# A change to a kernel

A Trainium2 kernel in Tile for eight cores. Each change is traced through the code before it is run; then its result is given, and at the end why.

## The inputs

From the reference program:

~~~python
D_MODEL = 2048
BATCH = 1
SEQ = 256
DEPTH = 1
N_META = 16
HEAD_DIM = 128
Q_BLOCK = 128
ROPE_THETA = 10000.0
EPS = 1e-6
NEG = -1e30
A_HEADS = 8
A_WIDTH = A_HEADS * HEAD_DIM
A_KV_RANK = 512
IDX_HEADS = 16
IDX_DIM = 64
TOPK_MAX = 256
B_HEADS = 8
B_WIDTH = B_HEADS * HEAD_DIM
N_GROUPS = 4
EXPERTS_PER_GROUP = 4
N_EXPERTS = N_GROUPS * EXPERTS_PER_GROUP
TOP_K_IN_GROUP = 2
D_FF_EXPERT = 512
IN_SPLITS = (A_WIDTH, A_KV_RANK, IDX_HEADS * IDX_DIM, IDX_DIM, IDX_HEADS,
             B_WIDTH, B_WIDTH, B_WIDTH, B_HEADS, D_MODEL, D_MODEL)
IN_WIDTH = (A_WIDTH + A_KV_RANK + IDX_HEADS * IDX_DIM + IDX_DIM + IDX_HEADS
            + 3 * B_WIDTH + B_HEADS + 2 * D_MODEL)
kernel_name = 'hybrid_dsa_fox_hier_moe'
_drawn_inputs = setup_float32
def setup_float32(seed: int = 0) -> dict:
    key = jax.random.key(0)
    ks = jax.random.split(key, 24)
    f32 = jnp.float32
    def nrm(k, shape, scale):
        return jax.random.normal(k, shape, f32) * scale
    def gain(k, shape):
        return 1.0 + 0.05 * jax.random.normal(k, shape, f32)
    return {
        'x': nrm(ks[0], (BATCH, SEQ, D_MODEL), 1.0),
        'meta_tokens': nrm(ks[1], (N_META, D_MODEL), 1.0),
        'g_mix': gain(ks[2], (DEPTH, D_MODEL)),
        'w_in': nrm(ks[3], (DEPTH, D_MODEL, IN_WIDTH), D_MODEL ** -0.5),
        'g_kv': gain(ks[4], (DEPTH, A_KV_RANK)),
        'w_kv_up': nrm(ks[5], (DEPTH, A_KV_RANK, 2 * A_WIDTH), A_KV_RANK ** -0.5),
        'g_idx_k': gain(ks[6], (DEPTH, IDX_DIM)),
        'b_f': 3.0 + nrm(ks[7], (DEPTH, B_HEADS), 0.5),
        'w_branch_a': nrm(ks[8], (DEPTH, A_WIDTH, D_MODEL), A_WIDTH ** -0.5),
        'w_branch_b': nrm(ks[9], (DEPTH, B_WIDTH, D_MODEL), B_WIDTH ** -0.5),
        'w_out': nrm(ks[10], (DEPTH, D_MODEL, D_MODEL), D_MODEL ** -0.5),
        'g_ffn': gain(ks[11], (DEPTH, D_MODEL)),
        'w_group': nrm(ks[12], (DEPTH, D_MODEL, N_GROUPS), D_MODEL ** -0.5),
        'b_group': nrm(ks[13], (DEPTH, N_GROUPS), 0.01),
        'w_expert': nrm(ks[14], (DEPTH, D_MODEL, N_EXPERTS), D_MODEL ** -0.5),
        'b_expert': nrm(ks[15], (DEPTH, N_EXPERTS), 0.01),
        'w_gate_e': nrm(ks[16], (DEPTH, N_EXPERTS, D_MODEL, D_FF_EXPERT), D_MODEL ** -0.5),
        'w_up_e': nrm(ks[17], (DEPTH, N_EXPERTS, D_MODEL, D_FF_EXPERT), D_MODEL ** -0.5),
        'w_down_e': nrm(ks[18], (DEPTH, N_EXPERTS, D_FF_EXPERT, D_MODEL), D_FF_EXPERT ** -0.5),
        'g_final': gain(ks[19], (D_MODEL,)),
    }
def setup_float32(seed=0):
    import zlib
    import numpy as np
    out = dict(_drawn_inputs(seed))
    spreads = {}
    factors = {'b_group': 3.516, 'b_expert': 17.9}
    for name, (base, spread) in spreads.items():
        noise = np.random.default_rng([zlib.crc32(name.encode()), seed]).standard_normal(out[name].shape)
        drawn = base * np.exp(spread * noise) if base else spread * noise
        out[name] = __import__('jax').numpy.asarray(drawn.astype(out[name].dtype))
    for name, factor in factors.items():
        out[name] = (out[name] * factor).astype(out[name].dtype)
    return out
def setup_inputs():
    return {k: jnp.asarray(v).astype(jnp.bfloat16) for k, v in setup_float32(0).items()}
~~~

## The kernel

This version passes the check below. Parts that the changes do not touch are left out, as marked.

~~~python
import numpy as np
import ml_dtypes
import concourse.bass as bass
from concourse import mybir
BF = mybir.dt.bfloat16
F32 = mybir.dt.float32
ALU = mybir.AluOpType
ACT = mybir.ActivationFunctionType
AX = mybir.AxisListType
GROUPS = [list(range(8))]
EPS = 1e-6
NEG = -1e30
SH = ("core_a", "core_b", "hbm")
T = 272
NB = 512
CAP = 64
def input_shard_spec():
    return {
        "b_f": (None, SH),
        "w_branch_a": (None, None, SH),
        "w_branch_b": (None, None, SH),
        "w_out": (None, None, SH),
# ... lines 23 to 29 left out
    }
def _positions():
    return np.concatenate([np.arange(16, 272), np.arange(16)])
def _rope(dim):
    half = dim // 2
    inv = 10000.0 ** (-np.arange(half, dtype=np.float64) / half)
    ang = inv[np.arange(128) % half][:, None] * _positions()[None, :]
    return np.cos(ang), np.sin(ang)
def _rot(dim):
    half = dim // 2
    r = np.zeros((128, 128))
    for m in range(128):
        if m % dim < half:
            r[m + half, m] = -1.0
        else:
            r[m - half, m] = 1.0
    return r
def _pack(packs):
    off, o = {}, 0
    for n, a in packs:
        off[n] = (o, a.shape[1])
        o += a.shape[1]
    return np.concatenate([a for _, a in packs], 1), off
def _tables():
    p = np.arange(128)
    ck, sk = _rope(128)
    ci, si = _rope(64)
    up = (p[:, None] <= p[None, :]).astype(np.float64)
# ... lines 58 to 69 left out
def kernel(tc, ins, outs):
    nc = tc.nc
    V, S, G, PE = nc.vector, nc.scalar, nc.gpsimd, nc.tensor
# ... lines 73 to 77 left out
    TOK = [(128, 0), (128, 128), (16, 256)]
    from contextlib import ExitStack
    with ExitStack() as top:
        top.enter_context(tc.manual_schedule())
        main = top.enter_context(tc.sbuf_pool(name="main", bufs=1))
        psum = top.enter_context(tc.psum_pool(name="psum", bufs=8))
        def ps(shape, dt=F32):
            return psum.tile(shape, dt, name="ps", tag="ps")
        def sb(name, shape, dt=F32, **kw):
            return main.tile(shape, dt, name=name, **kw)
        ID = sb("ID", [128, 128], BF)
        C1 = sb("C1", [128, c1n.shape[1]], BF)
        C2 = sb("C2", [128, c2n.shape[1]], BF)
        CF = sb("CF", [128, cfn.shape[1]])
        UP = sb("UP", [128, 256], BF)
        IDF = sb("IDF", [128, 128])
        DUP = sb("DUP", [64, 128], BF)
        RDUP = sb("RDUP", [64, 128], BF)
        KIDX = sb("KIDX", [128, T], BF)
        IOTA = sb("IOTA", [128, 64])
        made = {"one": UP[:, 128:256], "dup": DUP, "rdup": RDUP, "kidx": KIDX, "idf": IDF, "iota": IOTA}
        def c(n, a=0, b=None):
            if n == "up":
                return UP[:, a:128 if b is None else b]
            if n in made:
                return made[n][:, :]
            t, offs = (C1, off1) if n in off1 else (C2, off2)
            o, w = offs[n]
            return t[:, o + a:o + (w if b is None else b)]
        def f(n):
            if n in made:
                return made[n][:, :]
            o, w = foff[n]
            return CF[:, o:o + w]
        EPSC = sb("EPSC", [128, 1])
        G.memset(EPSC[:], EPS)
        S.preload_act_table_set("natural_log_exp_and_others")
        MH = sb("MH", [128, 2])
        G.memset(MH[:], -0.5)
        def rsqrt(dst, src, tmp, scale=1.0, bias=0.0):
            S.activation(tmp, src, ACT.Ln, scale=scale, bias=bias)
            S.activation(dst, tmp, ACT.Exp, scale=-0.5)
        WU0 = sb("WU0", [128, 16, NB], BF)
        XX = sb("XX", [128, 4096 + 16 * T], BF, tag="wu1")
        KV = sb("KV", [65, 2048 + 8 * 260 + 16 * T], BF, tag="wg1")
        WB = sb("WB", [128, 2, 8, 256], BF, tag="WB")
        WBA, WBB = WB[:, 0], WB[:, 1]
        WO = sb("WO", [128, 16, 256], BF)
        WR = sb("WR", [128, 2, 20], BF)
        WRf = sb("WRf", [128, 2, 20])
        XO = sb("XO", [128, 2, 256], BF)
        XOT = sb("XOT", [128, 2, 256], BF)
# ... lines 130 to 133 left out
        GF = sb("GF", [128, 256], BF)
        GL = sb("GL", [128, 256], BF)
        RB = sb("RB", [128, 20], BF)
        gates = [sb(f"gate{b}", [128, 2, 256], BF) for b in range(2)]
        mB = sb("mB", [128, 2, 256])
        X = XX[:, 0:4096].rearrange("p (t d) -> p t d", t=2)
        xT = XX[:, 4096:].rearrange("p (k t) -> p k t", k=16)
        XM = sb("XM", [128, 2048], BF, tag="wvf")
        fb = sb("fb", [128, 2, 8], BF)
        fbG = sb("fbG", [128, 8, 2, 8], BF)
        KO = 2048 + 8 * 260
# ... lines 145 to 155 left out
        DEPTH = 4
        SYNC = mybir.DependencyInfo(mybir.DependencyClass.Sync, mybir.DependencyReason.DATA)
        queue = []
        def small(o, i):
            nc.sync.dma_start(out=o, in_=i)
        def ld(o, i, eng=None, throttle=True):
            d = (eng or nc.sync).dma_start(out=o, in_=i)
            if throttle and len(queue) >= DEPTH:
                tc.add_manual_dep(d.ins, queue[-DEPTH].ins.name, SYNC, reason="pace loads")
            queue.append(d)
        def wload(tile_ap, cols, step):
            src = cols.rearrange("(k p) c -> p k c", p=128)
            n = src.shape[1]
            for k in range(0, n, step):
                ld(tile_ap[:, k:k + step, :], src[:, k:k + step, :])
# ... lines 171 to 195 left out
        WQ = sb("WQ", [128, 4, 16, 128], BF, tag="wd1")
# ... lines 197 to 213 left out
        wvf = sb("wvf", [128, 16, 129], BF, tag="wvf")
# ... lines 215 to 229 left out
        H = [slice(0, 1024), slice(1024, 2048)]
        def squares(eng, src, a, j):
            o = junk[0:src.shape[0], 0 if eng is S else 1, H[a]]
            if eng is S:
                S.activation(o, src, ACT.Square, accum_out=sq[0:src.shape[0], a, j:j + 1])
            else:
                V.scalar_tensor_tensor(o, src, 1.0, src, op0=ALU.mult, op1=ALU.mult, accum_out=sq[0:src.shape[0], a, j:j + 1])
# ... lines 237 to 259 left out
        V.tensor_tensor(ss[:], sq[:, 0, :], sq[:, 1, :], op=ALU.add)
        def project(w, n):
            p = ps([128, n])
            for k in range(16):
                PE.matmul(p[:], w[:, k, :], xT[:, k, 0:n], start=(k == 0), stop=(k == 15))
            return p
        def rope(dst, raw, rot, cos, sin, n, nm):
            p = ps([128, n])
            PE.matmul(p[:], rot, raw[:], start=True, stop=True)
            t1 = sb("t1" + nm, [128, n], BF, tag="t1", bufs=2)
            t2 = sb("t2" + nm, [128, n], BF, tag="t2", bufs=2)
            V.tensor_tensor(t1[:], raw[:], cos, op=ALU.mult)
            V.tensor_tensor(t2[:], p[:], sin, op=ALU.mult)
            V.tensor_tensor(dst[:], t1[:], t2[:], op=ALU.add)
# ... lines 274 to 287 left out
        for i, (n, o) in enumerate(TOK[0:2]):
            PE.matmul(p[:, o:o + n], ss[0:n, i:i + 1].to_broadcast([n, 128]), IDF[0:n, 0:n], start=True, stop=True)
        PE.matmul(p[:, 256:272], ssm[:].to_broadcast([128, 128]), SEL16[:], start=True, stop=True)
        p16 = ps([16, 1])
        PE.matmul(p16[:], SEL16[:], ssm[:], start=True, stop=True)
# ... lines 293 to 304 left out
        wio = sb("wio", [80, 4, 32])
        V.tensor_copy(wio[64:80], wiT[64:80, bass.ds(pidv * 32, 32)].unsqueeze(1).to_broadcast([16, 4, 32]))
        rsqrt(krs[:], krs[:], krs[:])
        rsqrt(rsb[:], p[:], msb[:], 1 / 2048, EPSC[:, 0:1])
# ... lines 309 to 321 left out
        for gh in range(2):
            V.tensor_tensor(prod[:, gh], own[:].rearrange("p (gl j gh) -> p gh gl j", gl=2, j=4, gh=2)[:, gh],
                            f("jm").unsqueeze(1).to_broadcast([128, 2, 4]), op=ALU.mult)
        V.tensor_reduce(wsel[:], prod[:].rearrange("p a b j -> p (a b) j"), axis=AX.X, op=ALU.add)
        p1, p2 = ps([128, T]), ps([128, T])
        PE.matmul(p1[:], DUP[:], kin[:], start=True, stop=True)
        PE.matmul(p2[:], RDUP[:], kin[:], start=True, stop=True)
        kc_i, ks_i, kiR = sb("kc_i", [128, T], BF), sb("ks_i", [128, T], BF), sb("kiR", [128, T], BF)
        V.tensor_tensor(kc_i[:], p1[:], c("ci"), op=ALU.mult)
        V.tensor_tensor(ks_i[:], p2[:], c("si"), op=ALU.mult)
        V.tensor_tensor(kiR[:], kc_i[:], ks_i[:], op=ALU.add)
        V.tensor_scalar(rsq[:], rs3[:, 0:2], 128 ** -0.5, None, op0=ALU.mult)
# ... lines 334 to 336 left out
        with tc.collective(replica_groups=GROUPS, shared_outs=[q_all[:], ckv_all, fbG[:]], sems=3) as cc:
# ... lines 338 to 346 left out
            for k in range(5):
                PE.matmul(pqa[:], wqa[:, k, :], xT[:, k, 0:256], start=(k == 0), stop=False)
            pg4, rl4 = [], []
            for g in range(4):
                e, gl = g // 2, g % 2
                p = ps([128, T])
                for j in range(4):
                    PE.matmul(p[32 * j:32 * j + 32, :], q_all[64 * e:64 * e + 64, gl * 4 + j, :], kiR[64 * e:64 * e + 64, :],
                              start=True, stop=True, tile_position=(64 * e, 32 * j))
                pg4.append(p)
            for g in range(4):
                r = sb("relu", [128, T], BF, bufs=4)
                if g % 2:
                    V.tensor_scalar(r[:], pg4[g][:], 0.0, None, op0=ALU.max)
                else:
                    S.activation(r[:], pg4[g][:], ACT.Relu)
                rl4.append(r)
            csq = sb("csq", [64, T], BF)
            S.activation(csq[:], ckv_send[0:64, :], ACT.Square, scale=512 ** -0.5)
            pcs = ps([65, T])
            PE.matmul(pcs[:], c("one")[0:64, 0:65], csq[:], start=True, stop=True)
            S.activation(ckv_send[64:65, :], pcs[64:65, :], ACT.Copy)
            p_s = ps([128, T])
            for g in range(4):
# ... lines 371 to 377 left out
        for k in range(5, 16):
            PE.matmul(pqa[:], wqa[:, k, :], xT[:, k, 0:256], start=False, stop=(k == 15))
        for r in range(4):
            S.activation(wkvs[0:64, r, 0:256], wkvu[:, r, :], ACT.Copy, scale=gT[0:64, 16 + r:17 + r])
        qa, qaR = sb("qa", [128, 256], BF), sb("qaR", [128, 256], BF)
        S.activation(qa[:], pqa[:], ACT.Copy)
        for r in range(4, 8):
            S.activation(wkvs[0:64, r, 0:256], wkvu[:, r, :], ACT.Copy, scale=gT[0:64, 16 + r:17 + r])
        pc_b = ps([128, T])
        for r in range(8):
            PE.matmul(pc_b[:], E65[:], ckv_all[:, r, :], start=(r == 0), stop=(r == 7))
        pqr = ps([128, 256])
        PE.matmul(pqr[:], c("r128"), qa[:], start=True, stop=True)
        G.tensor_copy(wvf[:, :, 128:129].rearrange("p k o -> p (k o)"),
                      fbG[:].rearrange("p r k h -> p (r k) h")[:, :, bass.ds(pidg, 1)].rearrange("p k o -> p (k o)"))
        rq = sb("rq", [128, 256], BF)
        S.activation(rq[:], pqr[:], ACT.Copy)
        crs, crs3 = sb("crs", [128, T]), sb("crs3", [128, 3])
        rsqrt(crs[:], pc_b[:], crs[:], 1.0, EPSC[:, 0:1])
# ... lines 397 to 405 left out
        for i, (n, o) in enumerate(TOK):
# ... lines 407 to 409 left out
            rsqrt(crs3[0:n, i:i + 1], p[0:n, 128:129], crs3[0:n, i:i + 1], 1.0, EPSC[0:n, 0:1])
            S.activation(va[0:n, i, :], p[0:n, 0:128], ACT.Copy, scale=crs3[0:n, i:i + 1])
        work = [sb(f"work{i}", [128, T]) for i in range(2)]
        m8 = sb("m8", [128, 9, 8])
# ... lines 414 to 428 left out
        for i, (n, o) in enumerate(TOK):
            p = ps([128, 129])
            for k in range(16):
                PE.matmul(p[0:n, :], xT[:, k, o:o + n], wvf[:, k, :], start=(k == 0), stop=(k == 15))
            S.activation(vb[0:n, i, :], p[0:n, 0:128], ACT.Copy, scale=rs3[0:n, i:i + 1])
            S.activation(fl[0:n, i:i + 1], p[0:n, 128:129], ACT.Identity, scale=rs3[0:n, i:i + 1], bias=bfcf[0:n, 0:1])
            if i == 0:
                PE.matmul(pkr[:], c("r128"), ka[:], start=True, stop=True)
                S.activation(rk[:], pkr[:], ACT.Copy)
        t1k, t2k = sb("t1ka", [128, T], BF, tag="t1", bufs=2), sb("t2ka", [128, T], BF, tag="t2", bufs=2)
        for t in range(2):
# ... lines 440 to 455 left out
        qb = sb("qb", [128, 256], BF)
        S.activation(qb[:], pq[:], ACT.Copy)
        pc = ps([128, T])
        parts = [(0, 128, [(0, 128, "up"), (2, 16, "one")]), (128, 128, [(0, 128, "one"), (1, 128, "up"), (2, 16, "one")]),
                 (256, 16, [(2, 16, "up")])]
        for o, w, terms in parts:
            terms = [(a, i, n, m) for i, n, m in terms for a in range(2)]
            for x, (a, i, n, m) in enumerate(terms):
                PE.matmul(pc[:, o:o + w], lh[0:n, a, i:i + 1].to_broadcast([n, 128]), c(m)[0:n, 0:w], start=(x == 0), stop=(x == len(terms) - 1))
        nb = sb("nb", [128, 2, T], tag="nb")
        for t in range(2):
# ... lines 467 to 470 left out
        TILES = [[0, 2], [0, 1, 2]]
        sms, pes = {}, {}
        def exps(srcs, scales, nm):
            mx, sm = sb("mx" + nm, [128, 2]), sb("sm" + nm, [128, 2])
            pe = [sb("pe" + nm, [128, T], BF, bufs=2) for t in range(2)]
            for t in range(2):
                V.tensor_reduce(mx[:, t:t + 1], srcs[t], axis=AX.X, op=ALU.max, negate=True)
                if scales is not None:
                    V.tensor_tensor(mx[:, t:t + 1], mx[:, t:t + 1], scales[:, t:t + 1], op=ALU.mult)
                S.activation(pe[t][:], srcs[t], ACT.Exp, bias=mx[:, t:t + 1], scale=1.0 if scales is None else scales[:, t:t + 1],
                             accum_out=sm[:, t:t + 1])
            return pe, sm
        def norm(pe, sm, t):
            V.reciprocal(sm[:, t:t + 1], sm[:, t:t + 1])
            V.tensor_scalar(pe[t][:], pe[t][:], sm[:, t:t + 1], None, op0=ALU.mult)
        def flip(pe, nm, t):
            pT = sb("pT" + nm, [128, 3, 128], BF, bufs=2)
            pt = ps([128, 3, 128], BF)
            for i in TILES[t]:
                n, o = TOK[i]
                PE.transpose(pt[0:n, i, :], pe[t][:, o:o + n], ID[:])
            V.tensor_copy(pT[:, 0:t + 1, :], pt[:, 0:t + 1, :])
            V.tensor_copy(pT[0:16, 2, :], pt[0:16, 2, :])
            return pT
        def values(dst, v, pT, t):
            py = ps([128, 128])
            for a, i in enumerate(TILES[t]):
                n = TOK[i][0]
                PE.matmul(py[:], v[0:n, i, :], pT[0:n, i, :], start=(a == 0), stop=(i == TILES[t][-1]))
            S.activation(dst[:, t * 128:(t + 1) * 128], py[:], ACT.Copy)
        def gate(b, t):
            p = ps([128, 256])
            for k in range(16):
                PE.matmul(p[:], GAB[:, b, k, t * 128:(t + 1) * 128], xT[:, k, 0:256], start=(k == 0), stop=(k == 15))
            return b, t, p
        def gate_out(b, t, p):
            gp = sb("gp", [128, 256], bufs=2)
            V.tensor_tensor(gp[:], p[:], rsb[:, 0:256], op=ALU.mult)
            S.activation(gates[b][:, t, :], gp[:], ACT.Tanh, scale=0.5)
        GAB = sb("GAB", [128, 2, 16, 256], BF, tag="wd0")
# ... lines 511 to 532 left out
        for t in range(2):
            PE.matmul(pA[t][:], qaR[:, t * 128:(t + 1) * 128], kaR[:], start=True, stop=False)
            for j in range(4):
                PE.matmul(pA[t][32 * j:32 * j + 32, :], ID[0:32, 0:32], mk[:, 4 * t + j, :], start=False, stop=True, tile_position=(0, 32 * j))
        peA, smA = exps([a[:] for a in pA], rsq, "A")
        g00 = gate(0, 0)
# ... lines 539 to 560 left out
        gate_out(*gate(1, 1))
        mG = sb("mG", [128, 8, 2, 256], BF, tag="wd0")
        m_send = sb("m_send", [128, 2, 256], BF)
        mA = sb("mA", [128, 2, 256], tag="nb")
        for t in range(2):
            p = ps([128, 256])
            for h in range(8):
                PE.matmul(p[:], WBA[:, h, t * 128:(t + 1) * 128], yaG[:, h, :], start=(h == 0), stop=(h == 7))
            V.scalar_tensor_tensor(mA[:, t, :], gates[0][:, t, :], 1.0, p[:], op0=ALU.add, op1=ALU.mult)
        for t in range(2):
            p = ps([128, 256])
            for h in range(8):
                PE.matmul(p[:], WBB[:, h, t * 128:(t + 1) * 128], ybG[:, h, :], start=(h == 0), stop=(h == 7))
            V.scalar_tensor_tensor(mB[:, t, :], gates[1][:, t, :], 1.0, p[:], op0=ALU.add, op1=ALU.mult)
            V.tensor_tensor(m_send[:, t, :], mA[:, t, :], mB[:, t, :], op=ALU.add)
        WG1 = sb("WG1", [128, 16, NB], BF, tag="wg1")
        WU1 = sb("WU1", [128, 16, NB], BF, tag="wu1")
        WG, WU = [WG0, WG1], [WU0, WU1]
        wload(WG1[:], ins["w_gate_e"][0, 1], 2)
        wload(WU1[:], ins["w_up_e"][0, 1], 2)
        WD1 = sb("WD1", [128, 4, 2048], BF, tag="wd1")
        wds = [ins["w_down_e"][0, e].rearrange("(k p) c -> p k c", p=128) for e in range(2)]
        for k in range(4):
            ld(WD1[:, k, :], wds[1][:, k, :])
        with tc.collective(replica_groups=GROUPS, shared_outs=[mG[:]], sems=2) as cc:
            for t in range(2):
                i0 = cc.remote_dma_broadcast_einops(mG[:, :, t, :], m_send[:, t, :], remote_sem=cc.sems[t], repeat="R p q -> S p R q")
            for t in range(2):
                cc.wait_inc(cc.sems[t], i0, acquire=[mG[:, :, t, :]])
        for d in range(2):
            p = ps([128, 256], BF)
            for t in range(2):
                PE.transpose(p[:, t * 128:(t + 1) * 128], XO[:, t, d * 128:(d + 1) * 128], ID[:])
            S.activation(XOT[:, d, :], p[:], ACT.Copy)
        V.tensor_copy(GFf[:], GFc[:])
        for d in range(2):
            V.tensor_scalar(WRf[:, d, :], WR[:, d, :], GFf[:, d:d + 1], None, op0=ALU.mult)
        hT = main.tile([128, 2, 256], F32, name="hT")
        u_send = main.tile([128, 2, 256], BF, name="u_send")
        rl_send = main.tile([128, 2, 21], F32, name="rl_send")
        hsq = main.tile([128, 2, 256], F32, name="hsq", tag="wckv")
        uG = main.tile([128, 8, 2, 256], BF, name="uG", tag="WO")
        rlG = main.tile([128, 8, 42], F32, name="rlG")
        po = [ps([128, 256]) for d in range(2)]
        for a in range(2):
            for d in range(2):
                for r in range(8):
                    PE.matmul(po[d][:], WO[:, 2 * r + a, d * 128:(d + 1) * 128], mG[:, r, a, :], start=(a == 0 and r == 0), stop=(a == 1 and r == 7))
        WD0 = main.tile([128, 4, 2048], BF, name="WD0", tag="wd0")
        WD = [WD0, WD1]
        for k in range(4):
            ld(WD0[:, k, :], wds[0][:, k, :])
        for d in range(2):
            V.scalar_tensor_tensor(hT[:, d, :], po[d][:], 0.5, XOT[:, d, :], op0=ALU.mult, op1=ALU.add)
            S.activation(hsq[:, d, :], hT[:, d, :], ACT.Square)
        p = ps([128, 2, 21])
        for t in range(2):
            ts = slice(t * 128, t * 128 + 128)
            for d in range(2):
                PE.matmul(p[:, t, 0:20], hT[:, d, ts], WRf[:, d, :], start=(d == 0), stop=(d == 1))
        for t in range(2):
            ts = slice(t * 128, t * 128 + 128)
            for d in range(2):
                PE.matmul(p[:, t, 20:21], hsq[:, d, ts], ONE1[:], start=(d == 0), stop=(d == 1))
        V.tensor_copy(rl_send[:], p[:])
        for t in range(2):
            pu = ps([128, 2, 128])
# ... lines 628 to 633 left out
        with tc.collective(replica_groups=GROUPS, shared_outs=[uG[:], rlG[:]], sems=2) as cc:
# ... lines 635 to 638 left out
            rl = main.tile([128, 2, 21], F32, name="rl")
            V.tensor_reduce(rl[:].rearrange("p t c -> p (t c)"), rlG[:].rearrange("p r c -> p c r"), axis=AX.X, op=ALU.add)
            rs2 = main.tile([128, 2], F32, name="rs2")
# ... lines 642 to 644 left out
        lgt = main.tile([128, 2, 20], F32, name="lgt")
        for t in range(2):
            V.scalar_tensor_tensor(lgt[:, t, :], rl[:, t, 0:20], rs2[:, t:t + 1], RB[:], op0=ALU.mult, op1=ALU.add)
        gm = main.tile([128, 2], F32, name="gm")
        V.tensor_reduce(gm[:], lgt[:, :, 0:4], axis=AX.X, op=ALU.max)
        gd = main.tile([128, 2, 4], F32, name="gd")
        V.tensor_tensor(gd[:], lgt[:, :, 0:4], gm[:].unsqueeze(2).to_broadcast([128, 2, 4]), op=ALU.subtract)
        gneg = main.tile([128, 2, 4], F32, name="gneg")
        V.tensor_scalar(gneg[:], gd[:], 0.0, NEG, op0=ALU.is_lt, op1=ALU.mult)
        em = main.tile([128, 2, 16], F32, name="em")
        e8 = main.tile([128, 2, 8], F32, name="e8")
        mskb = main.tile([128, 2, 16], BF, name="mskb")
        ew = main.tile([128, 2, 16], F32, name="ew")
        den = main.tile([128, 2], F32, name="den")
        V.tensor_tensor(em[:].rearrange("p t (g e) -> p (t g) e", g=4), lgt[:, :, 4:20].rearrange("p t (g e) -> p t g e", g=4),
                        gneg[:].rearrange("p t g -> p (t g)").unsqueeze(2).to_broadcast([128, 8, 4]), op=ALU.add)
        for t in range(2):
            V.max(e8[:, t, :], em[:, t, :])
        V.tensor_tensor(mskb[:], em[:], e8[:, :, 1:2].to_broadcast([128, 2, 16]), op=ALU.is_ge)
        vv = main.tile([128, 2, 16], F32, name="vv")
        for t in range(2):
            p = ps([128, 16])
            if t == 1:
                PE.matmul(p[:], c("one"), mskb[:, 0, :], start=True, stop=False)
            PE.matmul(p[:], c("up", 0, 128), mskb[:, t, :], start=(t == 0), stop=True)
            V.tensor_tensor(vv[:, t, :], p[:], mskb[:, t, :], op=ALU.mult)
        pn = ps([128, 16])
        for t in range(2):
            PE.matmul(pn[:], c("one"), mskb[:, t, :], start=(t == 0), stop=(t == 1))
        for i in range(4):
            p = ps([128, 512])
            PE.matmul(p[:], WU0[:, 0, 0:128], WU0[:, 0, 0:512], start=True, stop=True)
        vo = main.tile([128, 2, 2], F32, name="vo")
        V.tensor_copy(vo[:], vv[:, :, bass.ds(pidv * 2, 2)])
        D = main.tile([128, 2, 2, 64], BF, name="D")
        for t in range(2):
            for e in range(2):
                V.tensor_scalar(D[:, t, e, :], f("iota"), vo[:, t, e:e + 1], rs2[:, t:t + 1], op0=ALU.is_equal, op1=ALU.mult)
        xg = main.tile([128, 16, 128], BF, name="xg", tag="tyaG")
        for b in range(4):
# ... lines 685 to 690 left out
            if b % 2:
                V.tensor_copy(xg[:, b * 4:b * 4 + 4, :], p[:])
            else:
                S.activation(xg[:, b * 4:b * 4 + 4, :], p[:], ACT.Copy)
        fullest = main.tile([128, 1], mybir.dt.int32, name="fullest")
        V.tensor_reduce(fullest[:], pn[:], axis=AX.X, op=ALU.max)
        ge = main.tile([128, 2, 4], F32, name="ge")
        S.activation(ge[:], gd[:], ACT.Exp)
        gs = main.tile([128, 2], F32, name="gs")
        V.tensor_reduce(gs[:], ge[:], axis=AX.X, op=ALU.add)
        V.tensor_tensor(ew[:], em[:], e8[:, :, 0:1].to_broadcast([128, 2, 16]), op=ALU.subtract)
        S.activation(ew[:], ew[:], ACT.Exp)
        V.tensor_tensor(ew[:], ew[:], mskb[:], op=ALU.mult)
        V.tensor_reduce(den[:], ew[:], axis=AX.X, op=ALU.add)
        V.tensor_tensor(den[:], den[:], gs[:], op=ALU.mult)
        V.reciprocal(den[:], den[:])
        gt = main.tile([128, 2, 16], BF, name="gt")
        for t in range(2):
            V.tensor_scalar(gt[:, t, :], ew[:, t, :], den[:, t:t + 1], 0.5, op0=ALU.mult, op1=ALU.mult)
        GR = main.tile([128, 8, 256], BF, name="GR", tag="tybG")
        mx16 = main.tile([128, 2, 2, 16, 64], BF, name="mx16", tag="WB")
        for i, src, eng in ((0, mskb, G), (1, gt, V)):
            eng.tensor_copy(mx16[:, i].rearrange("p t e s -> p (t e) s"),
                          src[:].rearrange("p t e -> p (t e)").unsqueeze(2).to_broadcast([128, 32, 64]))
        py = [ps([128, 512]) for _ in range(4)]
        act = [main.tile([128, 4, 64], BF, name=f"act{e}") for e in range(2)]
        mx8 = mx16[:].rearrange("p i t (r e) s -> p i t r (e s)", e=2)
        def combiner(r):
            mr, gr = [mx8[:, 0, t, r] for t in range(2)], [mx8[:, 1, t, r] for t in range(2)]
            p = ps([128, 2, 256])
            PE.matmul(p[:, 0, :], mr[0], c("up", 0, 256), start=True, stop=False)
            PE.matmul(p[:, 0, 128:256], mr[1], c("up", 0, 128), start=False, stop=True)
            for t in range(2):
                PE.matmul(p[:, 1, t * 128:(t + 1) * 128], gr[t], ID[:], start=True, stop=True)
            g2 = main.tile([128, 256], F32, name="g2", tag="gp", bufs=2)
            S.activation(g2[:], p[:, 1, :], ACT.Copy)
            V.scalar_tensor_tensor(GR[:, r, :], p[:, 0, :], f("slot"), g2[:], op0=ALU.is_equal, op1=ALU.mult)
        for e in range(2):
            pg, pu2 = ps([128, 4, 64]), ps([128, 4, 64])
            for w, p in ((WG[e], pg), (WU[e], pu2)):
                for ft in range(4):
                    if e == 1 and ((p is pg and ft > 0) or (p is pu2 and ft < 3)):
                        combiner(ft - 1 if p is pg else 3 + ft)
                    for k in range(16):
                        PE.matmul(p[:, ft, :], w[:, k, ft * 128:(ft + 1) * 128], xg[:, k, e * 64:(e + 1) * 64],
                                  start=(k == 0), stop=(k == 15))
            th = main.tile([128, 4, 64], F32, name="th", tag="lg", bufs=2)
            S.activation(th[:], pg[:], ACT.Tanh, scale=0.5)
            V.scalar_tensor_tensor(th[:], th[:], 1.0, pg[:], op0=ALU.add, op1=ALU.mult)
            V.tensor_tensor(act[e][:], th[:], pu2[:], op=ALU.mult)
            if e == 1:
                for r in range(6, 8):
                    combiner(r)
        ys = main.tile([128, 8, 256], BF, name="ys", tag="wvf")
        for e in (1, 0):
            for ft in range(4):
                for n in range(4):
                    PE.matmul(py[n][64 * e:64 * e + 64, :], act[e][:, ft, :], WD[e][:, ft, n * 512:(n + 1) * 512],
                              start=(ft == 0), stop=(ft == 3), tile_position=(0, 64 * e))
        for n in range(4):
            dst = ys[:, 2 * n:2 * n + 2, :].rearrange("p s c -> p (s c)")
            if n % 2:
                V.tensor_copy(dst, py[n][:])
            else:
                S.activation(dst, py[n][:], ACT.Copy)
        sl2 = main.tile([128, 1], F32, name="sl2")
        def further():
            V.tensor_scalar(vo[:], vo[:], -float(CAP), None, op0=ALU.add)
            V.tensor_scalar(sl2[:], sl2[:], float(CAP), None, op0=ALU.add)
            D2 = main.tile([128, 2, 2, 64], BF, name="D2", tag="D2")
            for t in range(2):
                for e in range(2):
                    V.tensor_scalar(D2[:, t, e, :], f("iota"), vo[:, t, e:e + 1], rs2[:, t:t + 1], op0=ALU.is_equal, op1=ALU.mult)
            xg2 = main.tile([128, 16, 128], BF, name="xg2", tag="tyaG")
            for b in range(4):
                p = ps([128, 4, 128])
                for i in range(4):
                    k = b * 4 + i
                    for t in range(2):
                        PE.matmul(p[:, i, :], uG[:, k // 2, t, (k % 2) * 128:(k % 2) * 128 + 128], D2[:, t].rearrange("p e s -> p (e s)"),
                                  start=(t == 0), stop=(t == 1))
                V.tensor_copy(xg2[:, b * 4:b * 4 + 4, :], p[:])
            pg, pu2 = ps([128, 512]), ps([128, 512])
            for w, p in ((WG, pg), (WU, pu2)):
                for e in range(2):
                    for k in range(16):
                        PE.matmul(p[64 * e:64 * e + 64, :], xg2[:, k, e * 64:(e + 1) * 64], w[e][:, k, :],
                                  start=(k == 0), stop=(k == 15), tile_position=(0, 64 * e))
            th2 = main.tile([128, 512], F32, name="th2", tag="nb")
            aa = main.tile([128, 2, 512], BF, name="aa", tag="wkw")
            a2, a2T = aa[:, 0], aa[:, 1].rearrange("p (f s) -> p f s", f=4)
            S.activation(th2[:], pg[:], ACT.Tanh, scale=0.5)
            V.scalar_tensor_tensor(th2[:], th2[:], 1.0, pg[:], op0=ALU.add, op1=ALU.mult)
            V.tensor_tensor(a2, th2[:], pu2[:], op=ALU.mult)
            p = ps([128, 4, 128], BF)
            for ft in range(4):
                PE.transpose(p[:, ft, :], a2[:, ft * 128:(ft + 1) * 128], ID[:])
            V.tensor_copy(a2T, p[:])
            ys2 = main.tile([128, 8, 256], BF, name="ys2", tag="tyaG")
            for n in range(4):
                p = ps([128, 512])
                for e in range(2):
                    for ft in range(4):
                        PE.matmul(p[64 * e:64 * e + 64, :], a2T[:, ft, 64 * e:64 * e + 64], WD[e][:, ft, n * 512:(n + 1) * 512],
                                  start=(ft == 0), stop=(ft == 3), tile_position=(0, 64 * e))
                V.tensor_copy(ys2[:, 2 * n:2 * n + 2, :].rearrange("p s c -> p (s c)"), p[:])
            yR2 = main.tile([128, 8, 256], BF, name="yR2")
            with tc.collective(replica_groups=GROUPS, shared_outs=[yR2[:]], sems=1) as cc:
                i0 = cc.remote_dma_broadcast_einops(yR2[:], ys2[:], remote_sem=cc.sems[0], rearrange="R p S c -> S p R c")
                cc.wait_inc(cc.sems[0], i0, acquire=[yR2[:]])
            ph = [ps([128, 256]) for t in range(2)]
            for r in range(8):
                p1, p2 = ps([128, 256]), ps([128, 256])
                PE.matmul(p1[:], mx8[:, 0, 0, r], c("up", 0, 256), start=True, stop=False)
                PE.matmul(p1[:, 128:256], mx8[:, 0, 1, r], c("up", 0, 128), start=False, stop=True)
                for t in range(2):
                    PE.matmul(p2[:, t * 128:(t + 1) * 128], mx8[:, 1, t, r], ID[:], start=True, stop=True)
                g2 = main.tile([128, 256], F32, name="g2", tag="gp", bufs=2)
                V.tensor_copy(g2[:], p2[:])
                gr2 = main.tile([128, 256], BF, name="gr2", tag="gr2")
                V.scalar_tensor_tensor(gr2[:], p1[:], sl2[:, 0:1], g2[:], op0=ALU.is_equal, op1=ALU.mult)
                for d in range(2):
                    PE.matmul(ph[d][:], yR2[:, r, d * 128:(d + 1) * 128], gr2[:], start=(r == 0), stop=(r == 7))
            for d in range(2):
                V.tensor_tensor(hT[:, d, :], hT[:, d, :], ph[d][:], op=ALU.add)
        most = nc.values_load(fullest[0:1, 0:1], min_val=0, max_val=256)
        with tc.If(most > CAP):
            V.tensor_copy(sl2[:], f("slot"))
            with tc.For_i(0, 256 // CAP - 1):
                further()
        pf = [[ps([128, 128]) for d in range(2)] for t in range(2)]
        for t in range(2):
            for d in range(2):
                PE.matmul(pf[t][d][:], hT[:, d, t * 128:(t + 1) * 128], IDF[:], start=True, stop=False)
        for i in range(2):
            p = ps([128, 512])
            PE.matmul(p[:], WD0[:, 0, 0:128], WD0[:, 0, 0:512], start=True, stop=True)
        yR = main.tile([128, 8, 256], BF, name="yR", tag="yR")
        with tc.collective(replica_groups=GROUPS, shared_outs=[yR[:]], sems=1) as cc:
            i0 = cc.remote_dma_broadcast_einops(yR[:], ys[:], remote_sem=cc.sems[0], rearrange="R p S c -> S p R c")
            cc.wait_inc(cc.sems[0], i0, acquire=[yR[:]])
        o_send = main.tile([128, 2, 256], BF, name="o_send")
        OO = main.tile([128, 2, 8, 256], BF, name="OO", tag="wg0")
        s_send = main.tile([128, 2, 2], F32, name="s_send")
        sG = main.tile([128, 2, 16], F32, name="sG")
        of = main.tile([128, 2, 8, 256], BF, name="of", tag="wg1")
        sf = main.tile([128, 2], F32, name="sf")
        for t in range(2):
            for d in range(2):
                for r in range(8):
                    PE.matmul(pf[t][d][:], GR[:, r, t * 128:(t + 1) * 128], yR[:, r, d * 128:(d + 1) * 128], start=False, stop=(r == 7))
            for d in range(2):
                cs = slice(d * 128, d * 128 + 128)
                V.tensor_tensor(o_send[:, t, cs], pf[t][d][:], GL[:, cs], op=ALU.mult)
                S.activation(hsq[:, 0, 0:128], pf[t][1 - d][:], ACT.Square, accum_out=s_send[:, t, 1 - d:2 - d])
        with tc.collective(replica_groups=GROUPS, shared_outs=[OO[:], sG[:]], sems=4) as cc:
            for t in range(2):
                i1 = cc.remote_dma_broadcast_einops(sG[:, t], s_send[:, t, :], remote_sem=cc.sems[2 + t], repeat="R p q -> S p (R q)")
                i0 = cc.remote_dma_broadcast_einops(OO[:, t], o_send[:, t, :], remote_sem=cc.sems[t], repeat="R p q -> S p R q")
            for t in range(2):
                cc.wait_inc(cc.sems[2 + t], i1, acquire=[sG[:, t]])
                V.tensor_reduce(sf[:, t:t + 1], sG[:, t], axis=AX.X, op=ALU.add)
                V.tensor_scalar(sf[:, t:t + 1], sf[:, t:t + 1], 1 / 2048, EPS, op0=ALU.mult, op1=ALU.add)
                G.tensor_tensor(sf[:, t:t + 1], sf[:, t:t + 1], MH[:, 0:1], op=ALU.pow)
                cc.wait_inc(cc.sems[t], i0, acquire=[OO[:, t]])
                V.tensor_scalar(of[:, t, 0:4], OO[:, t, 0:4, :], sf[:, t:t + 1], None, op0=ALU.mult)
                S.activation(of[:, t, 6:8], OO[:, t, 6:8, :], ACT.Copy, scale=sf[:, t:t + 1])
                V.tensor_scalar(of[:, t, 4:6], OO[:, t, 4:6, :], sf[:, t:t + 1], None, op0=ALU.mult)
                for q in range(2):
                    nc.sync.dma_start(out=out[0, t * 128:(t + 1) * 128, q * 1024:(q + 1) * 1024],
                                      in_=of[:, t, q * 4:q * 4 + 4].rearrange("p r c -> p (r c)"))
~~~

## The check

Each version is built for the chip and then run in the instruction-level simulator with its race detector on. The run must end, and the outputs must be finite and agree with the reference within bounds. A version can fail by a data race, a semaphore race, a deadlock, NaN or inf, wrong values, a read of memory that it has not written, or a refusal by the build. The simulator fills memory that was never written with NaN and refuses most reads of bytes that still belong to an earlier tile. Tile gives a tile its slot at its first write; tiles of one tag take their slots in the order in which the code first writes them, while other ready work may be reordered; a deadlock over slots is found when the kernel is built.

## Change 1, to the kernel above

~~~diff
--- before.py
+++ after.py
@@ -578,10 +578,10 @@
         WG, WU = [WG0, WG1], [WU0, WU1]
         wload(WG1[:], ins["w_gate_e"][0, 1], 2)
         wload(WU1[:], ins["w_up_e"][0, 1], 2)
-        WD1 = sb("WD1", [128, 4, 2048], BF, tag="wd1")
+        WD0 = sb("WD0", [128, 4, 2048], BF, tag="wd1")
         wds = [ins["w_down_e"][0, e].rearrange("(k p) c -> p k c", p=128) for e in range(2)]
         for k in range(4):
-            ld(WD1[:, k, :], wds[1][:, k, :])
+            ld(WD0[:, :, k * 512:(k + 1) * 512], wds[0][:, :, k * 512:(k + 1) * 512])
         with tc.collective(replica_groups=GROUPS, shared_outs=[mG[:]], sems=2) as cc:
             for t in range(2):
                 i0 = cc.remote_dma_broadcast_einops(mG[:, :, t, :], m_send[:, t, :], remote_sem=cc.sems[t], repeat="R p q -> S p R q")
@@ -606,10 +606,10 @@
             for d in range(2):
                 for r in range(8):
                     PE.matmul(po[d][:], WO[:, 2 * r + a, d * 128:(d + 1) * 128], mG[:, r, a, :], start=(a == 0 and r == 0), stop=(a == 1 and r == 7))
-        WD0 = main.tile([128, 4, 2048], BF, name="WD0", tag="wd0")
+        WD1 = main.tile([128, 4, 2048], BF, name="WD1", tag="wd0")
         WD = [WD0, WD1]
         for k in range(4):
-            ld(WD0[:, k, :], wds[0][:, k, :])
+            ld(WD1[:, :, k * 512:(k + 1) * 512], wds[1][:, :, k * 512:(k + 1) * 512])
         for d in range(2):
             V.scalar_tensor_tensor(hT[:, d, :], po[d][:], 0.5, XOT[:, d, :], op0=ALU.mult, op1=ALU.add)
             S.activation(hsq[:, d, :], hT[:, d, :], ACT.Square)
@@ -704,31 +704,47 @@
         V.tensor_reduce(den[:], ew[:], axis=AX.X, op=ALU.add)
         V.tensor_tensor(den[:], den[:], gs[:], op=ALU.mult)
         V.reciprocal(den[:], den[:])
-        gt = main.tile([128, 2, 16], BF, name="gt")
-        for t in range(2):
-            V.tensor_scalar(gt[:, t, :], ew[:, t, :], den[:, t:t + 1], 0.5, op0=ALU.mult, op1=ALU.mult)
+        vg = main.tile([128, 2, 2, 16], BF, name="vg")
+        V.tensor_copy(vg[:, 0], vv[:])
+        for t in range(2):
+            V.tensor_scalar(vg[:, 1, t, :], ew[:, t, :], den[:, t:t + 1], 0.5, op0=ALU.mult, op1=ALU.mult)
         GR = main.tile([128, 8, 256], BF, name="GR", tag="tybG")
-        mx16 = main.tile([128, 2, 2, 16, 64], BF, name="mx16", tag="WB")
-        for i, src, eng in ((0, mskb, G), (1, gt, V)):
-            eng.tensor_copy(mx16[:, i].rearrange("p t e s -> p (t e) s"),
-                          src[:].rearrange("p t e -> p (t e)").unsqueeze(2).to_broadcast([128, 32, 64]))
-        py = [ps([128, 512]) for _ in range(4)]
+        vgT = main.tile([16, 512], BF, name="vgT")
         act = [main.tile([128, 4, 64], BF, name=f"act{e}") for e in range(2)]
-        mx8 = mx16[:].rearrange("p i t (r e) s -> p i t r (e s)", e=2)
+        def flip_gates():
+            p = ps([16, 512], BF)
+            for i in range(4):
+                PE.transpose(p[:, i * 128:(i + 1) * 128], vg[:, i // 2, i % 2, :], ID[:])
+            V.tensor_copy(vgT[:], p[:])
+        def spread(r):
+            p = ps([128, 512])
+            PE.matmul(p[:], ID[0:16, 2 * r:2 * r + 2].unsqueeze(2).to_broadcast([16, 2, 64]), vgT[:], start=True, stop=True)
+            return p
         def combiner(r):
-            mr, gr = [mx8[:, 0, t, r] for t in range(2)], [mx8[:, 1, t, r] for t in range(2)]
-            p = ps([128, 2, 256])
-            PE.matmul(p[:, 0, :], mr[0], c("up", 0, 256), start=True, stop=False)
-            PE.matmul(p[:, 0, 128:256], mr[1], c("up", 0, 128), start=False, stop=True)
-            for t in range(2):
-                PE.matmul(p[:, 1, t * 128:(t + 1) * 128], gr[t], ID[:], start=True, stop=True)
+            p = spread(r)
             g2 = main.tile([128, 256], F32, name="g2", tag="gp", bufs=2)
-            S.activation(g2[:], p[:, 1, :], ACT.Copy)
-            V.scalar_tensor_tensor(GR[:, r, :], p[:, 0, :], f("slot"), g2[:], op0=ALU.is_equal, op1=ALU.mult)
+            S.activation(g2[:], p[:, 256:512], ACT.Copy)
+            V.scalar_tensor_tensor(GR[:, r, :], p[:, 0:256], f("slot"), g2[:], op0=ALU.is_equal, op1=ALU.mult)
+        ys = main.tile([128, 8, 256], BF, name="ys", tag="wvf")
+        def evac(e, n, src, eng):
+            dst = ys[64 * e:64 * e + 64, 2 * n:2 * n + 2, :].rearrange("p s c -> p (s c)")
+            if eng is S:
+                S.activation(dst, src, ACT.Copy)
+            else:
+                V.tensor_copy(dst, src)
+        def down(e, py):
+            for a in range(2):
+                for ft in range(4):
+                    for b in range(2):
+                        n = 2 * a + b
+                        PE.matmul(py[n], act[e][:, ft, :], WD[e][:, ft, n * 512:(n + 1) * 512],
+                                  start=(ft == 0), stop=(ft == 3), tile_position=(0, 64 * b))
         for e in range(2):
             pg, pu2 = ps([128, 4, 64]), ps([128, 4, 64])
             for w, p in ((WG[e], pg), (WU[e], pu2)):
                 for ft in range(4):
+                    if e == 0 and p is pu2 and ft == 2:
+                        flip_gates()
                     if e == 1 and ((p is pg and ft > 0) or (p is pu2 and ft < 3)):
                         combiner(ft - 1 if p is pg else 3 + ft)
                     for k in range(16):
@@ -738,21 +754,17 @@
             S.activation(th[:], pg[:], ACT.Tanh, scale=0.5)
             V.scalar_tensor_tensor(th[:], th[:], 1.0, pg[:], op0=ALU.add, op1=ALU.mult)
             V.tensor_tensor(act[e][:], th[:], pu2[:], op=ALU.mult)
-            if e == 1:
-                for r in range(6, 8):
-                    combiner(r)
-        ys = main.tile([128, 8, 256], BF, name="ys", tag="wvf")
-        for e in (1, 0):
-            for ft in range(4):
-                for n in range(4):
-                    PE.matmul(py[n][64 * e:64 * e + 64, :], act[e][:, ft, :], WD[e][:, ft, n * 512:(n + 1) * 512],
-                              start=(ft == 0), stop=(ft == 3), tile_position=(0, 64 * e))
+        for r in range(6, 8):
+            combiner(r)
+        py = [ps([128, 512]) for _ in range(6)]
+        y0 = [py[n // 2][64 * (n % 2):64 * (n % 2) + 64, :] for n in range(4)]
+        y1 = [py[2 + n][64 * (n % 2):64 * (n % 2) + 64, :] for n in range(4)]
+        down(0, y0)
+        down(1, y1)
         for n in range(4):
-            dst = ys[:, 2 * n:2 * n + 2, :].rearrange("p s c -> p (s c)")
-            if n % 2:
-                V.tensor_copy(dst, py[n][:])
-            else:
-                S.activation(dst, py[n][:], ACT.Copy)
+            evac(0, n, y0[n], S if n < 2 else V)
+        for n in range(4):
+            evac(1, n, y1[n], V if n % 2 else S)
         sl2 = main.tile([128, 1], F32, name="sl2")
         def further():
             V.tensor_scalar(vo[:], vo[:], -float(CAP), None, op0=ALU.add)
@@ -800,15 +812,11 @@
                 cc.wait_inc(cc.sems[0], i0, acquire=[yR2[:]])
             ph = [ps([128, 256]) for t in range(2)]
             for r in range(8):
-                p1, p2 = ps([128, 256]), ps([128, 256])
-                PE.matmul(p1[:], mx8[:, 0, 0, r], c("up", 0, 256), start=True, stop=False)
-                PE.matmul(p1[:, 128:256], mx8[:, 0, 1, r], c("up", 0, 128), start=False, stop=True)
-                for t in range(2):
-                    PE.matmul(p2[:, t * 128:(t + 1) * 128], mx8[:, 1, t, r], ID[:], start=True, stop=True)
+                p1 = spread(r)
                 g2 = main.tile([128, 256], F32, name="g2", tag="gp", bufs=2)
-                V.tensor_copy(g2[:], p2[:])
+                V.tensor_copy(g2[:], p1[:, 256:512])
                 gr2 = main.tile([128, 256], BF, name="gr2", tag="gr2")
-                V.scalar_tensor_tensor(gr2[:], p1[:], sl2[:, 0:1], g2[:], op0=ALU.is_equal, op1=ALU.mult)
+                V.scalar_tensor_tensor(gr2[:], p1[:, 0:256], sl2[:, 0:1], g2[:], op0=ALU.is_equal, op1=ALU.mult)
                 for d in range(2):
                     PE.matmul(ph[d][:], yR2[:, r, d * 128:(d + 1) * 128], gr2[:], start=(r == 0), stop=(r == 7))
             for d in range(2):
@@ -842,7 +850,7 @@
             for d in range(2):
                 cs = slice(d * 128, d * 128 + 128)
                 V.tensor_tensor(o_send[:, t, cs], pf[t][d][:], GL[:, cs], op=ALU.mult)
-                S.activation(hsq[:, 0, 0:128], pf[t][1 - d][:], ACT.Square, accum_out=s_send[:, t, 1 - d:2 - d])
+                S.activation(hsq[:, 0, 0:128], pf[t][d][:], ACT.Square, accum_out=s_send[:, t, d:d + 1])
         with tc.collective(replica_groups=GROUPS, shared_outs=[OO[:], sG[:]], sems=4) as cc:
             for t in range(2):
                 i1 = cc.remote_dma_broadcast_einops(sG[:, t], s_send[:, t, :], remote_sem=cc.sems[2 + t], repeat="R p q -> S p (R q)")
~~~

### Trace

1. The hunks, in the diff's order.
- WD0/WD1 swap: `WD0` takes tag "wd1" and is loaded early; `WD1` takes tag "wd0" after `mG`. Each load is cut on the last axis (512 columns) instead of on k.
- `gt` and `mx16` (tag "WB") go. `vg` [128,2,2,16] BF, `vgT` [16,512] BF, `flip_gates`, `spread`, a new `combiner`, and `evac` and `down` come in. `ys` (tag "wvf") is declared earlier.
- The e loop: `flip_gates()` at e=0, `pu2`, ft=2. `combiner(6)` and `combiner(7)` follow the loop. `py` becomes six banks, with views `y0` and `y1`.
- The evacuation is eight half-tile copies.
- `further` uses `spread(r)` in place of the `mx8` matmuls.
- The final Square reads `pf[t][d]` instead of `pf[t][1 - d]`.

2. Down weights. `WD0[:, :, k*512:(k+1)*512]` for k=0..3 covers columns 0-511, 512-1023, 1024-1535 and 1536-2047 over all four k rows, from the same slice of `wds[0]`. `WD1` does likewise from `wds[1]`. `WD = [WD0, WD1]` keeps expert order. Four `ld` calls remain at each place, so `queue[-DEPTH]` pacing counts as before. Does anything read a tile before it exists? The filler `PE.matmul(p[:], WD0[:, 0, 0:128], WD0[:, 0, 0:512], ...)` comes after the load. "wd1" held `WQ`, and in printed lines "wd0" held `GAB` then `mG`. `WD1` is first written after the code has issued the `po` matmuls that read `mG`. Each run is 1 KiB. Nothing is lost here.

3. What `vg` holds. `vg[:, 0]` is `vv`, the inclusive rank times the mask: for t=1, `one` sums `mskb[:, 0]`, then `up` adds the running count. Ranks go up to 256, and bf16 represents integers up to 256 exactly. `vg[:, 1, t, :]` has the arithmetic of the old `gt`, also in bf16. Both halves are written before `flip_gates`.

4. `flip_gates`. i=0..3 transposes `vg[:, 0, 0]`, `vg[:, 0, 1]`, `vg[:, 1, 0]` and `vg[:, 1, 1]`, each [128,16], into `p[:, i*128:(i+1)*128]`, [16,128]. Output dtype equals input dtype, and 512 BF columns are 1024 bytes, inside one bank. The Trainium skill's PSUM page says a 2-byte transpose writes pairs and never accumulates; here runs are 128 long, unit step, starting at bytes 0, 256, 512 and 768, so each pair fills an aligned word. Its clearing of bits in the bank hurts nothing, as all four only overwrite. `V.tensor_copy(vgT[:], p[:])` reads 16 partitions, all written.

5. `spread(r)`. The stationary operand is `ID[0:16, 2r:2r+2]` broadcast to [16,2,64], 128 columns: column m is `ID[:, 2r + m//64]`. With K=16 on partitions 0-15 for both operands, the output is `vgT[2r + m//64, t]`. r=0 gives experts 0 and 1; r=3 gives 6 and 7; r=7 gives 14 and 15, the last rows. The moving operand is 512 columns and the output exactly one fp32 bank. Is the access pattern legal? Partitions come from dim 0, and later dims are steps of 1 and 0 in the same row. Passing code uses a zero-step stationary in `ss[0:n, i:i+1].to_broadcast([n, 128])`, though with one free dimension. The Trainium skill mentions a 3D weight pattern only for DoubleRow, but describes an operand generally as a start and step/count pairs up to 4-D. A builder refusal remains a small doubt.

6. Is the combiner's meaning unchanged? The old code compared the unmasked running count with `f("slot")` and multiplied by the masked gate. For a selected token, rank times mask equals the running count. For an unselected one the gate is 0, since `ew` is multiplied by `mskb`, so the product is 0 whichever way the comparison falls. The table of "slot" is in the left-out part, but this argument does not need its base. `further` shifts `sl2` by 64 as before, and the same equality holds.
V and S both read bank `p` in `combiner`: V needs `g2`, which S writes, so V comes second by data dependence. In the SCALAR_TENSOR_TENSOR, one tensor is in PSUM and `g2` is in SBUF, so VectorE has only one PSUM tensor.

7. Coverage of r. At e=1, `pg` with ft=1,2,3 gives `combiner` 0,1,2; `pu2` with ft=0,1,2 gives 3,4,5; the loop after gives 6 and 7. All eight rows of `GR` are written before `pf` reads them. `vgT` is written during e=0, before `combiner(0)`.

8. PSUM slots, eight of 2 KiB. `py` was four tiles; now six, called after the combiners. Peak candidates: `pg` and `pu2` of e=1 plus the six `py`, or combiner tiles still unread. Could PE wait on a reader that waits on PE? The readers of `pg` and `pu2` (`th`, `act`) need only earlier matmuls, and the combiner readers need only `spread` and `g2`. `flip_gates` has three tiles live, and its V copy follows V work that needs only router results. `pf` needs four slots: these come free by `evac`, whose inputs are earlier matmuls. No cycle forms. In `further`, `ph` takes two slots and `p1` takes turns in the rest.

9. `down`. For a=0, ft=0..3, b=0,1: n=0,1 into `py[0]` for e=0, partitions 0-63 and 64-127. a=1 uses `py[1]`. For e=1, `y1[n]` is `py[2+n]`, half n%2. `tile_position=(0, 64 * b)` has b = n%2, agreeing with each output's start partition. Does interleaving two groups in bank `py[0]` break accumulation? The b=1 `start` at ft=0 comes after b=0's `start`. The skill's zero region is the bank times the written quadrants: b=0 clears quadrants 0,1 and b=1 clears 2,3, so neither clears the other's bits. They are different column tiles of the same row tile, which may share a bank. WD column slice n*512 is preserved per n.

10. `evac`. For e=0: n=0,1 on S from `py[0]`, n=2,3 on V from `py[1]`, so no bank is shared between those engines. For e=1, the four banks differ. Destinations `ys[64e:64e+64, 2n:2n+2]` tile all of `ys` for n=0..3 and both e. Shifted cases: e=0, n=1 and n=3 read partitions 64-127 and write 0-63; e=1, n=0 and n=2 do the reverse. Starts are quadrant-aligned with 64 partitions, and the skill's VectorE page treats input and output start quadrants as separate quantities; it states no equal-start rule for ACT. The unwritten halves of `py[2]` to `py[5]` are never read. `ys` is whole before the broadcast.

11. Final Square. V multiplies `pf[t][d]`, and S then squares the same bank. Can they collide? Tile serializes any same-bank pair of two engines within a tensor. The former form also read each bank from both engines (S on `pf[t][1]`, then V on it), with only that ordering. `accum_out` goes to column d, so both columns are written, and `hsq` scratch is written by S alone.

12. Leftovers. `gt`, `mx16` and `mx8` have no remaining reader in printed lines. SBUF growth is 1024 + 128 − 64 bytes a partition, as `mx16` shared "WB" with an equal 8192-byte tile; the whole total cannot be formed.

13. Weighing. No fault survives. The riskiest new access is the stationary `ID[0:16, 2 * r:2 * r + 2].unsqueeze(2).to_broadcast([16, 2, 64])`, closed by its 128 columns against `ps([128, 512])` and dim 0 alone carrying partitions. After it come the partition-shifting copies. A refusal by the build would be the likeliest failure; the forecast is a pass.

Verdict before the run: it passes the check (chance of passing: 82 in 100).

### Result

The version was refused by the build.

~~~text
AssertionError: matmul: the stationary operand (lhsT) lowers to [[128, 16], [1, 2], [0, 64]], which must be a [K, M] pattern with exactly one free dimension (got 3 dims including the partition dim); slice or rearrange lhsT so its free dims merge (the compiler back end: "RHS AP can only have one free dimension")
~~~

## Trying a fix

The message prints the stationary operand as [[128, 16], [1, 2], [0, 64]]: 16 partitions, then two free dimensions. That is `ID[0:16, 2 * r:2 * r + 2].unsqueeze(2).to_broadcast([16, 2, 64])` in the changed `spread(r)`. Two neighbouring columns step by 1, and each repeats 64 times at step 0, so the pair cannot merge into one run of 128. The passing `ss[0:n, i:i + 1].to_broadcast([n, 128])` has only one free dimension. Steps 5 and 13 named this doubt but set it aside. A repair can supply the same 128 columns at one step for every `r`. A written-out [16, 1024] selector does so for both callers, and tag "WB", which `mx16` left, holds it. The other printed stationary operands each have one free dimension.

~~~diff
--- before.py
+++ after.py
@@ -711,4 +711,6 @@
         GR = main.tile([128, 8, 256], BF, name="GR", tag="tybG")
         vgT = main.tile([16, 512], BF, name="vgT")
+        sel = main.tile([16, 1024], BF, name="sel", tag="WB")
+        G.tensor_copy(sel[:].rearrange("p (e s) -> p e s", e=16), ID[0:16, 0:16].unsqueeze(2).to_broadcast([16, 16, 64]))
         act = [main.tile([128, 4, 64], BF, name=f"act{e}") for e in range(2)]
         def flip_gates():
@@ -719,5 +721,5 @@
         def spread(r):
             p = ps([128, 512])
-            PE.matmul(p[:], ID[0:16, 2 * r:2 * r + 2].unsqueeze(2).to_broadcast([16, 2, 64]), vgT[:], start=True, stop=True)
+            PE.matmul(p[:], sel[:, 128 * r:128 * r + 128], vgT[:], start=True, stop=True)
             return p
         def combiner(r):
~~~

Columns 128r to 128r+127 of `sel` hold identity column 2r 64 times, then 2r+1 64 times, now at step 1. The selector needs 2048 of the 8192 bytes in slot "WB" and adds nothing there. Its copy waits for the branch matmuls, as the `mx16` copy did. What remains is the 1088 bytes that `vg` and `vgT` add against `gt`, the partition-shifting copies in `evac`, and the six `py` banks, none of which a run has yet shown. A pass is likely. Chance of passing: 82 in 100.

The patched version passed the check.

The run confirms that reading `sel[:, 128 * r:128 * r + 128]` cures the refusal. It also shows that the 1088 added bytes, the `evac` copies and the six `py` banks pass the check, though the patched version was not run on a chip. Both callers of `spread` are mended by the one line. Given up is the read straight from `ID`: one Pool copy now comes first, into 2048 bytes a partition of slot "WB", which was already reserved.

## Why change 1 failed

The deciding rule comes from the message, which quotes the compiler back end: a matmul's stationary operand has a partition dim and exactly one free dim. Two free dims, each with a count above 1, merge only if the outer step equals the inner step times the inner count. Here that product is 0 and the outer step is 1. Before the change, `mx16` protected these lines: its `tensor_copy` wrote the repeats out, so `mx8[:, 0, t, r]` was one run of 128 at step 1.

On a chip. The build refuses this version, so no program exists and nothing reaches a chip.

The trace in hindsight. Step 5 went wrong. It formed the right shape, "[16,2,64], 128 columns", asked "Is the access pattern legal?", and answered from the general account of operands as a start and up to 4-D step/count pairs. That is the encoding's limit and does not show that every operand of a matmul may use it. Step 5 even noted that the passing `ss` operand has "one free dimension", yet kept the difference as "a small doubt". Writing out the lowered pattern and trying to merge its free dims would have settled it. Step 13 then closed the access by its 128 columns and by dim 0 alone carrying partitions, neither of which says anything about the number of free dims. It did rank this access as the riskiest, and it named a refusal by the build as the likeliest failure. The pass of the patched version bears out the deciding steps 6, 8, 9 and 10.

To carry over. When a change feeds a matmul's stationary operand straight from a broadcast or sliced view, write its step and count pairs and check that the free dims merge into one; a correct column count does not settle it.
